# A change to a kernel

A Trainium2 kernel in raw Bass. Each change is traced through the code before it is run; then its result is given, and at the end why.

## The inputs

From the reference program:

~~~python
D_MODEL = 1024
BATCH = 1
SEQ = 512
DEPTH = 2
GDN_HEADS = 8
GDN_HEAD_DIM = 64
GDN_WIDTH = GDN_HEADS * GDN_HEAD_DIM
GDN_CONV = 4
GDN_CHUNK = 64
MLA_HEADS = 8
MLA_Q_RANK = 256
MLA_KV_RANK = 128
MLA_NOPE = 64
MLA_ROPE = 32
MLA_QK = MLA_NOPE + MLA_ROPE
MLA_V = 64
MLA_WIDTH = MLA_HEADS * MLA_V
ROPE_THETA = 10000.0
Q_BLOCK = 128
NEG_INF = -1e30
IN_SPLITS = (GDN_WIDTH, GDN_WIDTH, GDN_WIDTH, GDN_WIDTH, GDN_HEADS, GDN_HEADS, MLA_Q_RANK, MLA_KV_RANK, MLA_ROPE)
IN_COLS = sum(IN_SPLITS)
MIX_WIDTH = GDN_WIDTH + MLA_WIDTH
RWKV_HEADS = 16
RWKV_HEAD_DIM = 64
DECAY_LORA = 64
AAA_LORA = 64
GATE_LORA = 160
RWKV_GN_EPS = 64e-5
D_FF = 4 * D_MODEL
EPS = 1e-6
kernel_name = "hybrid_gdn_mla_rwkv7_adaln"
~~~

The reference program's inputs, by name, type and shape:

~~~text
x: float32 [1, 512, 1024]
c: float32 [1, 1024]
positions: int32 [1, 512]
w_mod: float32 [2, 1024, 6144]
b_mod: float32 [2, 6144]
w_in0: float32 [1, 1024, 2480]
gdn_conv_w: float32 [1, 4, 1536]
gdn_a_log: float32 [1, 8]
gdn_dt_bias: float32 [1, 8]
gdn_norm_gain: float32 [1, 64]
mla_q_norm_gain: float32 [1, 256]
mla_kv_norm_gain: float32 [1, 128]
mla_w_uq: float32 [1, 256, 768]
mla_w_ukv: float32 [1, 128, 1024]
mla_q_head_gain: float32 [1, 96]
mla_k_head_gain: float32 [1, 96]
w_out0: float32 [1, 1024, 1024]
rwkv_mu: float32 [1, 6, 1024]
rwkv_w_r: float32 [1, 1024, 1024]
rwkv_w_k: float32 [1, 1024, 1024]
rwkv_w_v: float32 [1, 1024, 1024]
rwkv_w_o: float32 [1, 1024, 1024]
rwkv_w0: float32 [1, 1024]
rwkv_w1: float32 [1, 1024, 64]
rwkv_w2: float32 [1, 64, 1024]
rwkv_a0: float32 [1, 1024]
rwkv_a1: float32 [1, 1024, 64]
rwkv_a2: float32 [1, 64, 1024]
rwkv_g1: float32 [1, 1024, 160]
rwkv_g2: float32 [1, 160, 1024]
rwkv_k_k: float32 [1, 1024]
rwkv_k_a: float32 [1, 1024]
rwkv_r_k: float32 [1, 16, 64]
rwkv_ln_gain: float32 [1, 1024]
rwkv_ln_bias: float32 [1, 1024]
w_up: float32 [2, 1024, 4096]
w_down: float32 [2, 4096, 1024]
~~~

## The kernel

This version passes the check below. Parts that the changes do not touch are left out, as marked.

~~~python
from contextlib import ExitStack
import concourse.bass as bass
from concourse import mybir
F32 = mybir.dt.float32
I32 = mybir.dt.int32
ALU = mybir.AluOpType
ACT = mybir.ActivationFunctionType
AX = mybir.AxisListType
P = 128
S = 512
D = 1024
KT = D // P
TT = S // P
C = 64
NCH = S // C
FF = 4096
FT = FF // P
GDN_W = 512
GDN_PAIRS = 4
RWKV_PAIRS = 8
HALVES = (slice(0, C), slice(C, P))
GATE_COL = 2048
DQ_COL, DKV_COL, KROPE_COL = 2064, 2320, 2448
REST = 2480 - GATE_COL
QK = 96
NOPE, ROPE, HALF = 64, 32, 16
LEVELS = 6
EPS, L2_EPS, GN_EPS = 1e-6, 1e-12, 64e-5
DECAY = 0.6065306597126334
LN_TABLE = "natural_log"
SUM_SLOTS = {False: [9], True: [3, 5, 6, 8]}
FILLS = [1] * 14
PREPS = {False: [2, 2, 2, 2, 2, 2, 2, 3, 3, 3, 3, 3, 3, 3], True: [1, 1, 0, 0, 1, 2, 1, 1, 1, 1, 2, 2, 2, 2]}
CONST_COLS = {}
_at = 0
for _name, _n in (("ident", P), ("ones", P), ("blk", P), ("istack", C), ("strictT", C), ("inclT", C),
                  ("level", LEVELS * C), ("level1T", C), ("causal", P), ("reset", S), ("invfreq", HALF),
# ... lines 38 to 40 left out
NCONST = _at
# ... lines 42 to 45 left out
def build(nc, I, out):
    with ExitStack() as ctx:
        def sb(name, shape, dt=F32):
            return ctx.enter_context(nc.sbuf_tensor(name, shape, dt))
        def sem(name):
            return ctx.enter_context(nc.semaphore(name))
        PS = ctx.enter_context(nc.psum_tensor("PS", [P, 8, S], F32))
        cst = sb("cst", [P, NCONST])
        def cc(name):
            at, n = CONST_COLS[name]
            return cst[:, at:at + n]
# ... lines 57 to 59 left out
        def level(n):
            return cc("level")[:, (n - 1) * C:n * C]
        def over_chunks(mask, n=NCH):
            return mask.unsqueeze(1).broadcast_to([P, n, C])
        def chunks(x):
            return x.rearrange("p (c t) -> p c t", c=NCH)
        def tokens(x):
            return x.rearrange("p c t -> p (c t)")
        def bank(j):
            return PS[:, j, :].rearrange("p (c t) -> p c t", c=NCH)
        def blocks2(j):
            return PS[:, j:j + 2, :].rearrange("p b (c t) -> p (b c) t", c=4)
        xT = sb("xT", [P, KT, S])
        hT = sb("hT", [P, KT, S])
        bmodT = sb("bmodT", [P, 96])
        t1T = sb("t1T", [P, T1_ROWS])
        t2T = sb("t2T", [P, T2_ROWS])
        modT = sb("modT", [P, 48])
        cond = sb("cond", [P, KT])
        cond_t = sb("cond_t", [P, 2, KT])
        sq = sb("sq", [P, 2, S])
        rs = sb("rs", [P, 2, S])
        ones1 = sb("ones1", [P, 1])
        ARENA = 40400
        arena = sb("arena", [P, ARENA])
        cursor = [0]
        def region(*shape):
            n = 1
            for x in shape:
                n *= x
            a = arena[:, cursor[0]:cursor[0] + n]
            cursor[0] += n
            assert cursor[0] <= ARENA, (cursor[0], shape)
            if len(shape) == 2:
                a = a.rearrange("p (a b) -> p a b", a=shape[0])
            if len(shape) == 3:
                a = a.rearrange("p (a b c) -> p a b c", a=shape[0], b=shape[1])
            return a
# ... lines 98 to 104 left out
        cursor[0] = 0
        mix0 = region(KT, S)
        pw = region(4, KT, P)
        EARLY_AT = cursor[0]
# ... lines 109 to 111 left out
        RB = [region(NCH, C) for _ in range(2)]
# ... lines 113 to 119 left out
        GROW_AT = cursor[0]
        ktok = [region(NCH, C) for _ in range(2)]
        RK = [region(NCH, C) for _ in range(2)]
        BROW_AT = cursor[0]
# ... lines 124 to 127 left out
        PAIR_END = cursor[0]
        Grow, Brow = (arena[:, at:at + GDN_PAIRS * S].rearrange("p (a b) -> p a b", a=GDN_PAIRS)
                      for at in (GROW_AT, BROW_AT))
        Gp = region(S)
        cb = region(3, S + 3)
        gcol, bcol, glast = region(NCH), region(NCH), region(NCH)
        gatew = region(KT, 16)
        mwring2 = region(2, KT, P)
        MACC2_AT = cursor[0]
        macc2 = region(4 * D)
        rA, rE, rB = tokens(AKs)[0:8], tokens(AKV)[0:8], tokens(WTs)[0:8]
        cursor[0] = PAIR_END
        xr, xk = region(KT, S), region(KT, S)
        lora = region(4, S)
        lw = pw[:, 3].rearrange("p k f -> p (k f)")[:, 0:4 * P].rearrange("p (a b) -> p a b", a=4)
        xv = mix0
        xx = arena[:, EARLY_AT:EARLY_AT + KT * S].rearrange("p (k s) -> p k s", k=KT)
        lw1 = arena[:, EARLY_AT + KT * S:EARLY_AT + KT * S + KT * 288].rearrange("p (k f) -> p k f", k=KT)
        cursor[0] = KT * S
        mlaw = region(KT, 416)
        assert cursor[0] <= EARLY_AT
        uq = region(2, 768)
        ukv = region(D)
# ... lines 151 to 162 left out
        prob = region(TT, S)
        probT = region(TT, S)
        negm, den, rden = region(TT), region(TT), region(TT)
        ropet = [x.rearrange("p a b -> p (a b)").rearrange("p (r t h d) -> p r t h d", r=4, t=TT, h=8)
                 for x in (prob, probT)]
        WRING_AT = cursor[0]
        assert cursor[0] <= MACC2_AT
        cursor[0] = 0
        hid = region(FT, S)
        MLP_AT = cursor[0]
        mwring1 = region(2, KT, 256)
        macc1 = region(6 * D)
        assert cursor[0] <= WRING_AT
        cursor[0] = WRING_AT
        wring = region(2, KT, 256)
        assert cursor[0] <= MACC2_AT
        cursor[0] = MLP_AT
        xout = region(2, D)
        tabs_landed, x_landed, cst_landed = sem("tabs_landed"), sem("x_landed"), sem("cst_landed")
        tabs_T, tabs_ready, x_T, x_ready = sem("tabs_T"), sem("tabs_ready"), sem("x_T"), sem("x_ready")
        cond_tanh, cond_ready = sem("cond_tanh"), sem("cond_ready")
        mw_landed = [sem("mw0_landed"), sem("mw1_landed")]
        pmw_landed = [sem("pmw0_landed"), sem("pmw1_landed")]
        lw1_landed = sem("lw1_landed")
        mw_used = sem("mw_used")
        macc_ready, mod_summed, mod_ready = sem("macc_ready"), sem("mod_summed"), sem("mod_ready")
        vec, act_, pool_ = sem("vec_steps"), sem("act_steps"), sem("pool_steps")
        sq_ready, sq_used, rstd_ready, h_ready = (
            sem("sq_ready"), sem("sq_used"), sem("rstd_ready"), sem("h_ready"))
        w_landed = [sem("w0_landed"), sem("w1_landed")]
        w_used, tile_out, tile_taken = sem("w_used"), sem("tile_out"), sem("tile_taken")
        gw_landed, rows_out, rows_t, rows_e, rows_l, rows_done, rows_bc, gates_ready = (
            sem("gw_landed"), sem("rows_out"), sem("rows_t"), sem("rows_e"), sem("rows_l"), sem("rows_done"),
            sem("rows_bc"), sem("gates_ready"))
        pw_landed = [sem(f"pw{j}_landed") for j in range(4)]
        lw_landed, low_out, proj_out, proj_act, proj_vec = (
# ... lines 199 to 229 left out
        class Steps:
            def __init__(self, eng, sem_):
                self.eng, self.sem, self.n, self.off = eng, sem_, 0, 0
            def __call__(self, ins):
                self.n += 1
                ins.then_inc(self.sem, 1)
                self.eng.wait_ge(self.sem, self.off + self.n)
            def tell(self, ins, sem_, value):
                ins.then_inc(sem_, 1)
                self.eng.wait_ge(sem_, value)
            def loop(self, count, steps, body):
                start = self.n
                with self.eng.Fori(0, count) as i:
                    self.off = i * steps
                    body(i)
                assert self.n - start == steps, f"the loop has {self.n - start} steps"
                self.off, self.n = 0, start + count * steps
        small8 = sb("small8", [8, 4])
        posT = sb("posT", [P, TT])
        gate_cols = sb("gate_cols", [P, KT])
        tmp_r = sq
        one = cc("eps")[:, 3:4]
        BLK = {"o0": 0, "up0": 4, "down0": 20, "o1": 36, "up1": 40, "down1": 56}
        TIL = {"o0": 0, "up0": 8, "down0": 40, "o1": 48, "up1": 56, "down1": 88}
        X_DONE = [None, 4 + 8, 4 + 48, 4 + 56]
        SHIFT, SCALE, GATE = (0, 24), (8, 32), (16, 40)
        def rotate(do, eng, a, x):
            tt = eng.tensor_tensor
            flat = x.rearrange("p t h d -> p (t h) d")
            do(tt(flat, flat, ssh[:, a].unsqueeze(2).broadcast_to([P, TT * 8, QK]), ALU.mult))
            do(tt(flat, flat, gains[:, a].unsqueeze(1).broadcast_to([P, TT * 8, QK]), ALU.mult))
            x1, x2 = x[:, :, :, NOPE:NOPE + HALF], x[:, :, :, NOPE + HALF:QK]
            cos, sin = (trig[:, :, b].unsqueeze(2).broadcast_to([P, TT, 8, HALF]) for b in range(2))
            for r, (y, f) in enumerate(((x1, cos), (x2, sin), (x2, cos), (x1, sin))):
                do(tt(ropet[a][:, r], y, f, ALU.mult))
            do(tt(x1, ropet[a][:, 0], ropet[a][:, 1], ALU.subtract))
            do(tt(x2, ropet[a][:, 2], ropet[a][:, 3], ALU.add))
        block = ctx.enter_context(nc.Block())
        @block.sync
        def _(sp):
            sp.dma_start(cst[:], I["const"][:, :]).then_inc(cst_landed, 16)
            def table(dst, src):
                sp.dma_start(dst, src).then_inc(tabs_landed, 16)
# ... lines 273 to 289 left out
            with sp.Fori(0, 4) as i:
                for s in range(2):
                    sp.wait_ge(mw_used, i * 2 + s + 1)
                    sp.dma_start(mwring[:, s], wm[:, :, bass.ds(i * 512 + s * 256, 256)]).then_inc(mw_landed[s], 16)
            win = I["w_in0"][0].rearrange("(k p) n -> p k n", p=P)
            sp.wait_ge(mod_ready, 1)
            sp.wait_ge(x_ready, KT)
            sp.dma_start(gatew, win[:, :, GATE_COL:GATE_COL + 16]).then_inc(gw_landed, 16)
# ... lines 298 to 308 left out
            def stream(name, wv, rows):
                b = BLK[name]
                n = wv.shape[2] // 256 * rows
                per = 2 * rows
                with sp.Fori(0, n // per) as i:
                    for s in range(per):
                        sp.wait_ge(w_used, i * per + b + s + 1)
                        r, col = s % rows, s // rows
                        sp.dma_start(wring[:, s % 2],
                                     wv[:, r * KT:(r + 1) * KT, bass.ds(i * 512 + col * 256, 256)]
                                     ).then_inc(w_landed[s % 2], 16)
            def view(w):
                return w.rearrange("(k p) n -> p k n", p=P)
            sp.wait_ge(macc_ready, 2)
            stream("o0", view(I["w_out0"][0]), 1)
            stream("up0", view(I["w_up"][0]), 1)
            stream("down0", view(I["w_down"][0]), 4)
            sp.wait_ge(tile_taken, 4 + 48)
            for name, a, n in (("rwkv_w1", 0, 64), ("rwkv_a1", 64, 64), ("rwkv_g1", 128, 160)):
                sp.dma_start(lw1[:, :, a:a + n], view(I[name][0])).then_inc(lw1_landed, 16)
            wp = [view(I[n][0]) for n in ("rwkv_w_r", "rwkv_w_k", "rwkv_w_v")]
            with sp.Fori(0, RWKV_PAIRS) as i:
                for j in range(3):
# ... lines 332 to 347 left out
        def _(pe):
            def mm(o, l, r, first=True, last=True):
                return pe.matmul(o, l, r, start=first, stop=last)
            def heads(o, l, r, c, first=True, last=True):
                for h in HALVES:
                    m = mm(o[h, c], l[h, c], r[h, c], first, last)
                return m
            def turned(o, src, by=None):
                for c in range(NCH):
                    for h in HALVES:
                        m = mm(o[h, c], src[h, c], istack[h] if by is None else by[h, c])
                return m
# ... lines 360 to 366 left out
            for k in range(KT):
                if k >= 2:
                    pe.wait_ge(x_ready, k - 1)
                for t in range(TT):
                    m = pe.transpose(PS[:, 4 + k % 2, t * P:(t + 1) * P], xtok[:, t, k * P:(k + 1) * P], ident)
                m.then_inc(x_T, 1)
            def mod_sums(acc, n, phase):
                pe.wait_ge(macc_ready, phase + 1)
                for j in range(n):
                    m = mm(PS[:, 7, j:j + 1], acc[:, j * P:(j + 1) * P], ones1[:])
                m.then_inc(mod_summed, 1)
            def norm_sums(idx):
                for k in range(KT):
                    pe.wait_ge(sq_ready, idx * KT + k + 1)
                    m = mm(PS[:, 6, :], ones, sq[:, k % 2], k == 0, k == KT - 1)
                    m.then_inc(sq_used, 1)
            norm_sums(0)
            mod_sums(macc, 16, 0)
            pe.wait_ge(gw_landed, 16)
            for j in range(2):
# ... lines 387 to 390 left out
            def projection(pair, j, src, landed, taken):
                for k in range(KT):
                    if k == 0:
                        pe.wait_ge(pw_landed[j], landed)
                        if taken is not None:
                            pe.wait_ge(proj_act, taken)
                    m = mm(PS[:, 6 + j % 2, :], pw[:, j, k], src[:, k], k == 0, k == KT - 1)
                    if k == KT - 1:
                        m.then_inc(proj_out, 1)
                    yield
# ... lines 401 to 413 left out
            def decayed(n, rw):
                pe.wait_ge(r1_ready, n)
                pe.wait_ge(fm_ready, 12 + (n - GDN_PAIRS) * 3 if rw else n * 3)
                for j, k in enumerate((S2, S3) if rw else (kf,)):
                    for c in range(NCH):
                        m = heads(blocks2(2 * j), chunks(k), R1.rearrange("p c a t -> p c (a t)"), c)
                m.then_inc(a_out, 1)
            def outputs(n, rw):
                k = n % 2
                pe.wait_ge(us_ready, 7 * n)
                pe.wait_ge(query_ready, n)
                for c in range(NCH):
                    for h in HALVES:
                        o = bank(4)[h, c]
                        mm(o, Hs[h, c], chunks(query_k[k])[h, c], True, False)
                        m = mm(o, U[h, c], RB[k][h, c], False, not rw)
                        if rw:
                            m = mm(o, Vs[k][h, c], RK[k][h, c], False, True)
                m.then_inc(y_out, 1)
            def post_sum(value, j, b):
                pe.wait_ge(post_sq, value)
                mm(PS[:, b, :], blk, sq[:, j]).then_inc(post_ss, 1)
# ... lines 436 to 506 left out
            def second_half(m, base, rw, count, fill):
# ... lines 508 to 531 left out
                if coming:
# ... lines 533 to 535 left out
                    turned(bank(2), chunks(vf)).then_inc(vs_out, 1)
                    turned(bank(3), chunks(S2 if rw else tmp), dgate if rw else None).then_inc(btok_out, 1)
                    fill(1)
                    if rw:
# ... lines 540 to 565 left out
                    def fill(k, source=early):
                        for _ in range(k):
                            next(source, None)
# ... lines 569 to 573 left out
            def gdn_sums(i):
                pe.wait_ge(head_sq, i * 2 + 2)
                for j in range(2):
                    m = mm(PS[:, 4 + j, :], blk, sq[:, j])
                m.then_inc(head_ss, 1)
                yield
            def spread_gates():
                pe.wait_ge(rows_done, 1)
                for p in range(GDN_PAIRS):
                    if p == GDN_PAIRS - 1:
                        pe.wait_ge(gates_ready, 1)
                    for j, src in enumerate((rA, rB)):
                        m = mm(PS[:, 2 * (p % 3) + j, :], cc("headsel")[0:8, p * P:(p + 1) * P], src)
                    if p >= GDN_PAIRS - 2:
                        m.then_inc(rows_bc, 1)
                pe.wait_ge(gates_ready, 2)
            pairs(GDN_PAIRS, 0, False, gdn_sums, [hT] * 4, spread_gates)
            pe.wait_ge(mlaw_landed, 16)
# ... lines 592 to 619 left out
            def turn_qk(hd):
                pe.wait_ge(hslice, hd)
                for t in range(TT):
                    pe.transpose(PS[0:QK, 0, t * P:(t + 1) * P], qh[:, t], ident)
                for t in range(TT):
                    m = pe.transpose(PS[0:QK, 1, t * P:(t + 1) * P], kh[:, t], ident)
                m.then_inc(qkT_out, 1)
            def scores(hd):
                pe.wait_ge(qkT_ready, hd)
                for t in range(TT):
                    mm(PS[:, 2 + t, 0:(t + 1) * P], qhT[0:QK, t * P:(t + 1) * P],
                       khT[0:QK, 0:(t + 1) * P]).then_inc(score_out, 1)
# ... lines 632 to 643 left out
                    if follow:
                        scores(hd + 1)
                    for kt in range(TT):
                        m = mm(PS[a * C:(a + 1) * C, 6 + a, kt * P:S], vh[a][:, kt], probT[:, kt, kt * P:S],
                               kt == 0, kt == TT - 1)
                    m.then_inc(o_out, 1)
            mod_sums(macc2, 32, 1)
            pe.wait_ge(mod_ready, 2)
            turn_qk(1)
            scores(1)
            with pe.Fori(0, 3) as i:
                attend(i, False)
            attend(3, True)
            pe.wait_ge(o_ready, 8)
            def tile(j, src, first, last, base, slot, mt, ready):
                for k in range(KT):
                    if ready is not None:
                        pe.wait_ge(h_ready, ready + k + 1)
                    m = mm(PS[:, j, :], wring[:, slot, k, mt * P:(mt + 1) * P], src[:, base + k],
                           first and k == 0, last and k == KT - 1)
                return m
            def stream(name, src, n, rows, ready=None):
                b, t0 = BLK[name], TIL[name]
                per = 2 * rows
                with pe.Fori(0, n // per) as i:
                    for s in range(per):
                        slot, r = s % 2, s % rows
                        pe.wait_ge(w_landed[slot], (i * (per // 2) + (b + s - slot) // 2 + 1) * 16)
                        for mt in range(2):
                            t = (s // rows) * 2 + mt
                            if r == 0:
                                pe.wait_ge(tile_taken, i * 4 + t0 + t + 1)
                            m = tile(t, src, r == 0, r == rows - 1, r * KT, slot, mt, ready)
                            if mt == 1 and r < rows - 1:
                                m.then_inc(w_used, 1)
                            elif r == rows - 1:
                                m.then_inc(tile_out, 1)
                        if r == rows - 1:
                            mm(PS[0:1, 7, 0:1], ones1[:], ones1[:]).then_inc(w_used, 1)
            stream("o0", mix0, 4, 1)
            norm_sums(1)
            stream("up0", hT, 16, 1, ready=KT)
            pe.wait_ge(tile_taken, 4 + 40)
            stream("down0", hid, 16, 4)
            mod_sums(macc1, 48, 2)
            norm_sums(2)
            pe.wait_ge(lw1_landed, 16 * 3)
            for j, (src, a, m_) in enumerate(((xr, 0, 64), (xk, 64, 64), (xv, 128, P), (xv, 256, 32))):
                for k in range(KT):
                    if j < 3:
                        pe.wait_ge(xmix_ready, j * KT + k + 1)
# ... lines 695 to 717 left out
            stream("up1", hT, 16, 1, ready=3 * KT)
            pe.wait_ge(tile_taken, 4 + 88)
            stream("down1", hid, 16, 4)
            pe.wait_ge(tile_taken, 4 + 96)
            for t in range(TT):
                for hf in range(2):
# ... lines 724 to 730 left out
        def _(dve):
            do = Steps(dve, vec)
            tt, ts, stt = dve.tensor_tensor, dve.tensor_scalar, dve.scalar_tensor_tensor
            dve.memset(ones1[:], 1.0).then_inc(tile_taken, 4)
            dve.wait_ge(tile_taken, 4)
            dve.memset(ones1[:], 1.0).then_inc(w_used, 2)
            dve.wait_ge(w_used, 2)
            dve.memset(ones1[:], 1.0).then_inc(mw_used, 2)
            dve.wait_ge(mw_used, 2)
            dve.memset(ones1[:], 1.0).then_inc(proj_out, 4)
            dve.wait_ge(proj_out, 4)
            dve.memset(ones1[:], 1.0).then_inc(low_out, 3)
            dve.wait_ge(low_out, 3)
            dve.memset(ones1[:], 1.0).then_inc(o_out, 1)
            dve.wait_ge(o_out, 1)
            dve.wait_ge(tabs_landed, 16 * 18)
# ... lines 747 to 756 left out
            do(stt(cond[:], cond_t[:, 1], 1.0, cond_t[:, 0], ALU.add, ALU.mult))
            do.tell(dve.tensor_copy(cond_t[:, 0], cond[:]), cond_ready, 1)
            def mod_block(i):
                for s in range(2):
                    dve.wait_ge(mw_landed[s], i * 16 + 16)
                    do(ts(mblk[:, s], mwring[:, s, 0], cond[:, 0:1], None, ALU.mult))
                    for k in range(1, KT - 1):
                        do(stt(mblk[:, s], mwring[:, s, k], cond[:, k:k + 1], mblk[:, s], ALU.mult, ALU.add))
                    do.tell(stt(macc[:, bass.ds(i * 512 + s * 256, 256)], mwring[:, s, KT - 1], cond[:, KT - 1:KT],
                                mblk[:, s], ALU.mult, ALU.add), mw_used, i * 2 + s + 3)
            do.loop(4, 14, mod_block)
            do.tell(dve.tensor_copy(cond_t[:, 0], cond[:]), macc_ready, 1)
            def mod_finish(layer, phase, a, b):
                dve.wait_ge(mod_summed, phase + 1)
                do(tt(modT[:, a:b], PS[:, 7, 0:b - a], bmodT[:, layer * 48 + a:layer * 48 + b], ALU.add))
                for g in SCALE:
                    if a <= g < b:
                        do(ts(modT[:, g:g + KT], modT[:, g:g + KT], 1.0, None, ALU.add))
                do.tell(dve.tensor_copy(cond_t[:, 0], cond[:]), mod_ready, phase + 1)
            def norm(idx):
                half = idx % 2
                dve.wait_ge(rstd_ready, idx + 1)
                for k in range(KT):
                    do.tell(stt(hT[:, k], xT[:, k], modT[:, SCALE[half] + k:SCALE[half] + k + 1], rs[:, 0],
                                ALU.mult, ALU.mult), hx_ready, idx * KT + k + 1)
            mod_finish(0, 0, 0, 16)
            do.tell(dve.memset(cb[:], 0.0), cb_zeroed, 1)
            norm(0)
            rC = tmp[0:8]
            dve.wait_ge(rows_out, 2)
            do(ts(rA, PS[0:8, 0, :], small8[:, 0:1], None, ALU.add))
            do.tell(stt(rE, rA, -1.0, rA, ALU.mult, ALU.min), rows_e, 1)
            dve.wait_ge(rows_l, 2)
            do(ts(rA, rA, 0.0, None, ALU.max))
            do(tt(rA, rA, rE, ALU.add))
            do(ts(rC, rA, small8[:, 2:3], -1.0, ALU.mult, ALU.mult))
            do(dve.tensor_tensor_scan(rA, reset[0:8, :], rC, 0.0, ALU.mult, ALU.add))
            do.tell(ts(rB, rB, 0.5, 0.5, ALU.mult, ALU.add), rows_done, 1)
            dve.wait_ge(gates_ready, 2)
            do(dve.memset(Hs[:, 0], 0.0))
            def inverse_steps(n, rw):
                q0, t0 = 5 * (n - 1), 6 * (n - 1)
                for lv in range(2, LEVELS + 1):
                    q = q0 + lv - 1
                    dve.wait_ge(p_out, q)
                    do.tell(tt(Pst, bank(1), over_chunks(level(lv)), ALU.mult), ps_ready, q)
                    yield
                    if lv < LEVELS:
                        dve.wait_ge(x_out, 4 * (n - 1) + lv - 1)
                        do.tell(tt(Xs, Xs, bank(2), ALU.add), xs_ready, q + 1)
                    dve.wait_ge(q_out, q)
                    do.tell(tt(XTs, XTs, bank(3), ALU.add), xt_ready, t0 + lv)
                    yield
            def state_steps(n):
                for c in range(NCH - 1):
                    dve.wait_ge(dh_out, 7 * (n - 1) + c + 1)
                    do.tell(stt(Hs[:, c + 1], Hs[:, c], egC[n % 3][:, c:c + 1], PS[:, 0, (c % 2) * C:(c % 2 + 1) * C],
                                ALU.mult, ALU.add), hs_ready, 7 * (n - 1) + c + 1)
                    yield
                    dve.wait_ge(w_out, 7 * (n - 1) + c + 1)
                    do.tell(tt(U[:, c + 1], U[:, c + 1], PS[:, 0, P + (c % 2) * C:P + (c % 2 + 1) * C], ALU.add),
                            us_ready, 7 * (n - 1) + c + 1)
                    yield
# ... lines 820 to 865 left out
            def pairs(count, base, rw, prepare, centre, settle):
                for m in range(-2, count):
                    first_half(m, base, rw, count, prepare, settle)
                    second_half(m, base, rw, count, centre)
                first_half(count, base, rw, count, prepare, settle)
            def silu(x, t):
                return stt(x, t, 1.0, x, ALU.add, ALU.mult)
            def gdn_prepare(i):
# ... lines 874 to 910 left out
                yield
                dve.wait_ge(gates_ready, n + 2)
                do.tell(tt(tmp, kf, S2, ALU.mult), fm_ready, i * 3 + 2)
                yield
# ... lines 915 to 925 left out
            def gdn_settle(i):
                dve.wait_ge(post_rs, i + 1)
                do(tt(mix0[:, i], PS[:, 4, :], rs[:, 0], ALU.mult))
                do.tell(stt(mix0[:, i], mix0[:, i], t2T[:, 59:60], zf[(i + 1) % 3], ALU.mult, ALU.mult), mix_ready, i + 1)
            pairs(GDN_PAIRS, 0, False, gdn_prepare, lambda i: None, gdn_settle)
            TWO_PI = 6.283185307179586
# ... lines 932 to 938 left out
            MAGIC = 12582912.0
# ... lines 940 to 966 left out
                    if (t, a) != (TT - 1, 1):
                        do(ins)
            do.tell(ins, ssh_ready, 1)
            dve.wait_ge(rsh_ready, 1)
            rotate(do, dve, 0, qall)
            do.tell(dve.tensor_copy(cond_t[:, 0], cond[:]), heads_ready, 1)
            mod_finish(0, 1, 16, 48)
            def softmax(at, hd):
                for t in range(TT):
                    dve.wait_ge(score_out, at + t + 1)
                    sc = PS[:, 2 + t, 0:(t + 1) * P]
                    do(tt(PS[:, 2 + t, t * P:(t + 1) * P], PS[:, 2 + t, t * P:(t + 1) * P], causal, ALU.add))
                    do(dve.tensor_reduce(negm[:, t:t + 1], sc, AX.X, ALU.max))
                    do.tell(ts(negm[:, t:t + 1], negm[:, t:t + 1], -float(QK) ** -0.5, None, ALU.mult),
                            max_ready, at + t + 1)
                for t in range(TT):
                    dve.wait_ge(exp_ready, at + t + 1)
                    do(dve.reciprocal(rden[:, t:t + 1], den[:, t:t + 1]))
                    ins = ts(prob[:, t, 0:(t + 1) * P], prob[:, t, 0:(t + 1) * P], rden[:, t:t + 1], None, ALU.mult)
                    if t == TT - 1:
                        do.tell(ins, prob_ready, hd)
                    else:
                        do(ins)
            def attend(i, last=False):
                for a in range(2):
                    hd = i * 2 + a + 1
                    if not (last and a == 1):
                        softmax(i * 8 + a * 4 + 4, hd + 1)
                    dve.wait_ge(o_out, hd + 1)
                    do.tell(dve.tensor_copy(mix0[a * C:(a + 1) * C, i + 4], PS[a * C:(a + 1) * C, 6 + a, :]),
                            o_ready, hd)
            softmax(0, 1)
            do.loop(3, 30, attend)
            attend(3, True)
            def residual(name, n, gate):
                def body(i):
                    for j in range(4):
                        dve.wait_ge(tile_out, i * 4 + TIL[name] + j + 1)
                        x = xT[:, i * 4 + j]
                        do.tell(stt(x, PS[:, j, :], gate_cols[:, bass.ds(i * 4 + j, 1)], x, ALU.mult, ALU.add),
                                tile_taken, i * 4 + TIL[name] + j + 5)
                do(dve.tensor_copy(gate_cols[:], modT[:, gate:gate + KT]))
                do.loop(n // 4, 0, body)
            def relu2(name):
                def body(i):
                    for j in range(4):
                        dve.wait_ge(tile_out, i * 4 + TIL[name] + j + 1)
                        do(ts(tmp_r[:, j % 2], PS[:, j, :], 0.0, None, ALU.max))
                        do.tell(tt(hid[:, i * 4 + j], tmp_r[:, j % 2], PS[:, j, :], ALU.mult),
                                tile_taken, i * 4 + TIL[name] + j + 5)
                do.loop(FT // 4, 4, body)
            residual("o0", KT, GATE[0])
            norm(1)
            relu2("up0")
            residual("down0", KT, GATE[1])
            mod_finish(1, 2, 0, 48)
            norm(2)
            dve.wait_ge(h_ready, 3 * KT)
            do(ts(xx[:, :, 0:1], hT[:, :, 0:1], -1.0, None, ALU.mult))
            for k in range(KT):
                do(tt(xx[:, k, 1:S], hT[:, k, 0:S - 1], hT[:, k, 1:S], ALU.subtract))
            for q, (j, x) in enumerate(((1, xr), (4, xk), (5, xv), (0, xr), (2, xk), (3, xv))):
                if q >= 3:
                    dve.wait_ge(lora_out, (1, 2, 4)[q - 3])
                for k in range(KT):
                    col = t1T[:, j * KT + k:j * KT + k + 1]
                    do.tell(stt(x[:, k], xx[:, k], col, hT[:, k], ALU.mult, ALU.add), xmix_ready, q * KT + k + 1)
            dve.wait_ge(lora_ready, 2)
            for j, r in ((2, P), (3, 32)):
# ... lines 1036 to 1039 left out
            def rwkv_prepare(i):
# ... lines 1041 to 1068 left out
                yield
                dve.wait_ge(gates_ready, GDN_PAIRS + 2 + i + 1)
                do(tt(dgate, over_chunks(istack), egC[n % 3].unsqueeze(2).broadcast_to([P, NCH, C]), ALU.mult))
                yield
# ... lines 1073 to 1081 left out
            def rwkv_centre(i):
                dve.wait_ge(post_ss, 4 + i * 2 + 1)
                do(stt(post, PS[:, 5, :], -1.0 / C, sq[:, 0], ALU.mult, ALU.add))
                do.tell(tt(sq[:, 1], post, post, ALU.mult), post_sq, 4 + i * 2 + 2)
            def rwkv_settle(i):
                n = i + GDN_PAIRS + 1
                dve.wait_ge(post_rs, n)
                do(tt(post, post, rs[:, 1], ALU.mult))
                do(ts(post, post, t1T[:, T1["ln_g"] + i:T1["ln_g"] + i + 1], t1T[:, T1["ln_b"] + i:T1["ln_b"] + i + 1],
                      ALU.mult, ALU.add))
                do(tt(post, post, bonus[n % 3], ALU.add))
                do.tell(tt(hT[:, i], post, zf[n % 3], ALU.mult), mix_ready, n)
# ... lines 1094 to 1099 left out
        def _(act):
# ... lines 1101 to 1107 left out
            def rsqrt(o, ps, scale, eps, sem_, value):
                do(fn(o, ps, ACT.Ln, scale=scale, bias=eps))
                do.tell(fn(o, o, ACT.Exp, scale=-0.5), sem_, value)
            def norm(idx):
                act.preload_act_table_set(LN_TABLE)
                for k in range(KT):
                    if idx:
                        act.wait_ge(tile_taken, X_DONE[idx] - KT + k + 1)
                    if k >= 2:
                        act.wait_ge(sq_used, idx * KT + k - 1)
                    do.tell(fn(sq[:, k % 2], xT[:, k], ACT.Square), sq_ready, idx * KT + k + 1)
                act.wait_ge(sq_used, idx * KT + KT)
                rsqrt(rs[:, 0], PS[:, 6, :], 1.0 / D, eps6, rstd_ready, idx + 1)
                for k in range(KT):
                    act.wait_ge(hx_ready, idx * KT + k + 1)
                    at = SHIFT[idx % 2] + k
                    do.tell(fn(hT[:, k], hT[:, k], ACT.Identity, bias=modT[:, at:at + 1]), h_ready, idx * KT + k + 1)
# ... lines 1125 to 1130 left out
            for p in range(GDN_PAIRS):
                act.wait_ge(rows_bc, 2 if p == GDN_PAIRS - 1 else 1)
                ins = fn(Grow[:, p], PS[:, 2 * (p % 3), :], ACT.Copy)
                do(ins)
# ... lines 1135 to 1139 left out
            def first_half(m, base, rw, count, copies, prepare, settle):
                n = m + base + 1
                if 0 <= m + 2 < count:
                    copies(m + 2, 2)
                if 1 <= m <= count:
                    act.preload_act_table_set(LN_TABLE)
                    settle(m - 1)
                if 0 <= m + 2 < count:
                    prepare(m + 2)
                if 0 <= m + 1 < count and rw:
                    act.wait_ge(akv_out, n + 1 - GDN_PAIRS)
                    do.tell(fn(AKV, bank(2), ACT.Copy), akv_ready, n + 1)
# ... lines 1152 to 1181 left out
            def pairs(count, base, rw, copies, prepare, square, settle):
                copies(0, 0)
                copies(0, 1)
                for m in range(-2, count):
                    first_half(m, base, rw, count, copies, prepare, settle)
                    second_half(m, base, rw, count, copies, square)
                first_half(count, base, rw, count, copies, prepare, settle)
            def gdn_copy(pair_, j):
                act.wait_ge(proj_out, pair_ * 4 + j + 5)
                do.tell(fn(cb[:, j, 3:3 + S], PS[:, 6 + j % 2, :], ACT.Copy), proj_act, pair_ * 5 + j + 1)
# ... lines 1192 to 1215 left out
            def gdn_square(i):
                do.tell(fn(sq[:, 0], PS[:, 4, :], ACT.Square), post_sq, i + 1)
            def gdn_settle(i):
                act.wait_ge(post_ss, i + 1)
                rsqrt(rs[:, 0], PS[:, 5, :], 1.0 / C, eps6, post_rs, i + 1)
# ... lines 1221 to 1249 left out
            def copy_qk(hd):
                act.wait_ge(qkT_out, hd)
                do(fn(qhT[0:QK], PS[0:QK, 0, :], ACT.Copy))
                do.tell(fn(khT[0:QK], PS[0:QK, 1, :], ACT.Copy), qkT_ready, hd)
            def exponentials(at):
                for t in range(TT):
                    act.wait_ge(max_ready, at + t + 1)
                    do.tell(fn(prob[:, t, 0:(t + 1) * P], PS[:, 2 + t, 0:(t + 1) * P], ACT.Exp,
                               bias=negm[:, t:t + 1], scale=float(QK) ** -0.5, accum_out=den[:, t:t + 1]),
                            exp_ready, at + t + 1)
# ... lines 1260 to 1286 left out
            def rwkv_copy(pair_, j):
                act.wait_ge(proj_out, 20 + pair_ * 3 + j + 1)
                if pair_:
                    act.wait_ge(r1_ready, pair_ + GDN_PAIRS)
                if pair_ and j == 2:
                    act.wait_ge(vs_out, pair_ + GDN_PAIRS)
                do.tell(fn((qf, kf, vf)[j], PS[:, 6 + j % 2, :], ACT.Copy), proj_act, 20 + pair_ * 6 + j + 1)
# ... lines 1294 to 1312 left out
            def rwkv_settle(i):
                act.wait_ge(post_ss, 4 + i * 2 + 2)
                rsqrt(rs[:, 1], PS[:, 4, :], 1.0 / C, epsgn, post_rs, i + GDN_PAIRS + 1)
# ... lines 1316 to 1323 left out
        @block.gpsimd
        def _(pool):
            do = Steps(pool, pool_)
            def copy(dst, src):
                pool.wait_ge(cst_landed, 16)
                return pool.tensor_copy(dst, src)
            pool.wait_ge(gates_ready, 2)
            def modulation(wm, i, blocks, first, ring, acc, fills, width):
                step = blocks * width
                def fetch(b):
                    col = bass.ds(i * step + first + b * width, width)
                    pool.dma_start(ring[:, b % 2], wm[:, :, col]).then_inc(pmw_landed[b % 2], 16)
                fetch(0)
                fetch(1)
                for b in range(blocks):
                    pool.wait_ge(pmw_landed[b % 2], i * (8 * blocks) + 16 * (fills + b // 2 + 1))
                    w = ring[:, b % 2]
                    do(pool.tensor_tensor(w, w, cond[:].unsqueeze(2).broadcast_to([P, KT, width]), ALU.mult))
                    do(pool.tensor_tensor(w[:, 0:4], w[:, 0:4], w[:, 4:8], ALU.add))
                    do(pool.tensor_tensor(w[:, 0:2], w[:, 0:2], w[:, 2:4], ALU.add))
                    do(pool.tensor_tensor(acc[:, bass.ds(i * step + b * width, width)], w[:, 0], w[:, 1], ALU.add))
                    if b + 2 < blocks:
                        fetch(b + 2)
            def view(layer):
                return I["w_mod"][layer].rearrange("(k p) n -> p k n", p=P)
            do.loop(GDN_PAIRS, 32, lambda i: modulation(view(0), i, 8, 2048, mwring2, macc2, 0, P))
            do.tell(pool.memset(mwring2[:, 0, 0], 0.0), macc_ready, 2)
            pool.wait_ge(rsh_ready, 1)
            rotate(do, pool, 1, kall)
            pool.wait_ge(heads_ready, 1)
            def slices(hd, slot):
                do(copy(qh, qall[:, :, hd - 1]))
                do(copy(kh, kall[:, :, hd - 1]))
                do.tell(copy(vh[slot], vall[:, :, hd - 1]), hslice, hd)
            def next_slices(i, last=False):
                for a in range(2):
                    hd = i * 2 + a + 1
                    if not (last and a == 1):
                        pool.wait_ge(qkT_out, hd)
                        pool.wait_ge(o_out, hd)
                        slices(hd + 1, 1 - a)
            slices(1, 0)
            do.loop(3, 4, next_slices)
            next_slices(3, True)
            pool.wait_ge(mod_ready, 2)
            pool.wait_ge(tile_taken, 4 + 8)
            do.loop(6, 16, lambda i: modulation(view(1), i, 4, 0, mwring1, macc1, 16, 256))
            do.tell(pool.memset(mwring1[:, 0, 0], 0.0), macc_ready, 3)
def constants():
    import numpy as np
    t = np.zeros((P, NCONST), np.float32)
    def put(name, a):
        at, n = CONST_COLS[name]
        t[:a.shape[0], at:at + n] = a
    j, i = np.meshgrid(np.arange(P) % C, np.arange(C), indexing="ij")
    put("ident", np.eye(P))
    put("ones", np.ones((P, P)))
    put("blk", np.kron(np.eye(2), np.ones((C, C))))
    put("istack", j == i)
    put("strictT", j < i)
    put("inclT", j <= i)
    def doubling(r, c, n):
        return (r >> n == c >> n) & ((r >> (n - 1)) % 2 == 1) & ((c >> (n - 1)) % 2 == 0)
    put("level", np.concatenate([doubling(j, i, n) for n in range(1, LEVELS + 1)], 1))
    put("level1T", doubling(i, j, 1))
    a, b = np.meshgrid(np.arange(P), np.arange(P), indexing="ij")
    put("causal", np.where(b <= a, 0.0, -1e30))
    put("reset", np.tile((np.arange(S) % C != 0).astype(np.float32), (P, 1)))
    put("invfreq", np.tile(np.float32(10000.0) ** (-np.arange(0, ROPE, 2, dtype=np.float32) / ROPE), (P, 1)))
    heads = np.zeros((8, GDN_PAIRS * P))
    for h in range(8):
        heads[h, h * C:(h + 1) * C] = 1
    put("headsel", heads)
    put("eps", np.tile(np.array([EPS, L2_EPS, GN_EPS, 1.0]), (P, 1)))
    return t
def kernel(**inputs):
# ... lines 1400 to 1405 left out
    for name, a in dict(inputs, const=constants()).items():
        a = _np.ascontiguousarray(a)
        arrays[f"in_{name}_dram"] = a
        args[name] = nc.dram_tensor(f"in_{name}_dram", a.shape, _mybir.dt.from_np(a.dtype), kind="ExternalInput").ap()
    out = nc.dram_tensor("out_0_dram", (1, S, D), F32, kind="ExternalOutput").ap()
# ... lines 1411 to 1414 left out
~~~

## The check

Each version is built for the chip and then run in the instruction-level simulator with its race detector on. The run must end, and the outputs must be finite and agree with the reference within bounds. A version can fail by a data race, a semaphore race, a deadlock, NaN or inf, wrong values, a read of memory that it has not written, or a refusal by the build. The simulator fills memory that was never written with NaN and refuses most reads of bytes that still belong to an earlier tile.

## Change 1, to the kernel above

~~~diff
--- before.py
+++ after.py
@@ -28,6 +28,9 @@
 EPS, L2_EPS, GN_EPS = 1e-6, 1e-12, 64e-5
 DECAY = 0.6065306597126334
 LN_TABLE = "natural_log"
+RING2_PAD = 459
+LAYER0_REST, EARLY_BLOCKS, O0_BLOCKS = 16, 7, 5
+REST_PARTS = ((16, 30), (30, 40), (40, 48))
 SUM_SLOTS = {False: [9], True: [3, 5, 6, 8]}
 FILLS = [1] * 14
 PREPS = {False: [2, 2, 2, 2, 2, 2, 2, 3, 3, 3, 3, 3, 3, 3], True: [1, 1, 0, 0, 1, 2, 1, 1, 1, 1, 2, 2, 2, 2]}
@@ -132,9 +135,11 @@
         cb = region(3, S + 3)
         gcol, bcol, glast = region(NCH), region(NCH), region(NCH)
         gatew = region(KT, 16)
-        mwring2 = region(2, KT, P)
+        cursor[0] += RING2_PAD
+        mwring2 = [region(KT, 256), None]
         MACC2_AT = cursor[0]
         macc2 = region(4 * D)
+        mwring2[1] = region(KT, 256)
         rA, rE, rB = tokens(AKs)[0:8], tokens(AKV)[0:8], tokens(WTs)[0:8]
         cursor[0] = PAIR_END
         xr, xk = region(KT, S), region(KT, S)
@@ -166,7 +171,7 @@
         ropet = [x.rearrange("p a b -> p (a b)").rearrange("p (r t h d) -> p r t h d", r=4, t=TT, h=8)
                  for x in (prob, probT)]
         WRING_AT = cursor[0]
-        assert cursor[0] <= MACC2_AT
+        assert cursor[0] <= MACC2_AT - KT * 256
         cursor[0] = 0
         hid = region(FT, S)
         MLP_AT = cursor[0]
@@ -175,7 +180,7 @@
         assert cursor[0] <= WRING_AT
         cursor[0] = WRING_AT
         wring = region(2, KT, 256)
-        assert cursor[0] <= MACC2_AT
+        assert cursor[0] <= MACC2_AT - KT * 256, (cursor[0], MACC2_AT)
         cursor[0] = MLP_AT
         xout = region(2, D)
         tabs_landed, x_landed, cst_landed = sem("tabs_landed"), sem("x_landed"), sem("cst_landed")
@@ -184,7 +189,8 @@
         mw_landed = [sem("mw0_landed"), sem("mw1_landed")]
         pmw_landed = [sem("pmw0_landed"), sem("pmw1_landed")]
         lw1_landed = sem("lw1_landed")
-        mw_used = sem("mw_used")
+        mw_used, rest_used = sem("mw_used"), sem("rest_used")
+        rest_landed = [sem("rest0_landed"), sem("rest1_landed")]
         macc_ready, mod_summed, mod_ready = sem("macc_ready"), sem("mod_summed"), sem("mod_ready")
         vec, act_, pool_ = sem("vec_steps"), sem("act_steps"), sem("pool_steps")
         sq_ready, sq_used, rstd_ready, h_ready = (
@@ -319,7 +325,6 @@
                                      ).then_inc(w_landed[s % 2], 16)
             def view(w):
                 return w.rearrange("(k p) n -> p k n", p=P)
-            sp.wait_ge(macc_ready, 2)
             stream("o0", view(I["w_out0"][0]), 1)
             stream("up0", view(I["w_up"][0]), 1)
             stream("down0", view(I["w_down"][0]), 4)
@@ -370,10 +375,10 @@
                 for t in range(TT):
                     m = pe.transpose(PS[:, 4 + k % 2, t * P:(t + 1) * P], xtok[:, t, k * P:(k + 1) * P], ident)
                 m.then_inc(x_T, 1)
-            def mod_sums(acc, n, phase):
+            def mod_sums(acc, n, phase, b=7):
                 pe.wait_ge(macc_ready, phase + 1)
                 for j in range(n):
-                    m = mm(PS[:, 7, j:j + 1], acc[:, j * P:(j + 1) * P], ones1[:])
+                    m = mm(PS[:, b, j:j + 1], acc[:, j * P:(j + 1) * P], ones1[:])
                 m.then_inc(mod_summed, 1)
             def norm_sums(idx):
                 for k in range(KT):
@@ -647,7 +652,10 @@
                         m = mm(PS[a * C:(a + 1) * C, 6 + a, kt * P:S], vh[a][:, kt], probT[:, kt, kt * P:S],
                                kt == 0, kt == TT - 1)
                     m.then_inc(o_out, 1)
-            mod_sums(macc2, 32, 1)
+            def rest_sums(part):
+                a, b = REST_PARTS[part]
+                mod_sums(macc2[:, (a - 16) * P:(b - 16) * P], b - a, part + 1, 5 if part else 7)
+            rest_sums(0)
             pe.wait_ge(mod_ready, 2)
             turn_qk(1)
             scores(1)
@@ -681,11 +689,13 @@
                         if r == rows - 1:
                             mm(PS[0:1, 7, 0:1], ones1[:], ones1[:]).then_inc(w_used, 1)
             stream("o0", mix0, 4, 1)
+            rest_sums(1)
             norm_sums(1)
             stream("up0", hT, 16, 1, ready=KT)
             pe.wait_ge(tile_taken, 4 + 40)
+            rest_sums(2)
             stream("down0", hid, 16, 4)
-            mod_sums(macc1, 48, 2)
+            mod_sums(macc1, 48, 4)
             norm_sums(2)
             pe.wait_ge(lw1_landed, 16 * 3)
             for j, (src, a, m_) in enumerate(((xr, 0, 64), (xk, 64, 64), (xv, 128, P), (xv, 256, 32))):
@@ -766,9 +776,9 @@
                                 mblk[:, s], ALU.mult, ALU.add), mw_used, i * 2 + s + 3)
             do.loop(4, 14, mod_block)
             do.tell(dve.tensor_copy(cond_t[:, 0], cond[:]), macc_ready, 1)
-            def mod_finish(layer, phase, a, b):
+            def mod_finish(layer, phase, a, b, at=7):
                 dve.wait_ge(mod_summed, phase + 1)
-                do(tt(modT[:, a:b], PS[:, 7, 0:b - a], bmodT[:, layer * 48 + a:layer * 48 + b], ALU.add))
+                do(tt(modT[:, a:b], PS[:, at, 0:b - a], bmodT[:, layer * 48 + a:layer * 48 + b], ALU.add))
                 for g in SCALE:
                     if a <= g < b:
                         do(ts(modT[:, g:g + KT], modT[:, g:g + KT], 1.0, None, ALU.add))
@@ -779,9 +789,20 @@
                 for k in range(KT):
                     do.tell(stt(hT[:, k], xT[:, k], modT[:, SCALE[half] + k:SCALE[half] + k + 1], rs[:, 0],
                                 ALU.mult, ALU.mult), hx_ready, idx * KT + k + 1)
+            def rest_block(b, done=None):
+                dve.wait_ge(rest_landed[b % 2], 16 * (b // 2 + 1))
+                w, o = mwring2[b % 2], macc2[:, b * 256:(b + 1) * 256]
+                do(ts(o, w[:, 0], cond[:, 0:1], None, ALU.mult))
+                for k in range(1, KT - 1):
+                    do(stt(o, w[:, k], cond[:, k:k + 1], o, ALU.mult, ALU.add))
+                do.tell(stt(o, w[:, KT - 1], cond[:, KT - 1:KT], o, ALU.mult, ALU.add), rest_used, b + 1)
+                if done is not None:
+                    do.tell(dve.tensor_copy(cond_t[:, 0], cond[:]), macc_ready, done)
             mod_finish(0, 0, 0, 16)
+            norm(0)
             do.tell(dve.memset(cb[:], 0.0), cb_zeroed, 1)
-            norm(0)
+            for b in range(3):
+                rest_block(b)
             rC = tmp[0:8]
             dve.wait_ge(rows_out, 2)
             do(ts(rA, PS[0:8, 0, :], small8[:, 0:1], None, ALU.add))
@@ -792,6 +813,8 @@
             do(ts(rC, rA, small8[:, 2:3], -1.0, ALU.mult, ALU.mult))
             do(dve.tensor_tensor_scan(rA, reset[0:8, :], rC, 0.0, ALU.mult, ALU.add))
             do.tell(ts(rB, rB, 0.5, 0.5, ALU.mult, ALU.add), rows_done, 1)
+            for b in range(3, EARLY_BLOCKS):
+                rest_block(b, 2 if b == EARLY_BLOCKS - 1 else None)
             dve.wait_ge(gates_ready, 2)
             do(dve.memset(Hs[:, 0], 0.0))
             def inverse_steps(n, rw):
@@ -970,7 +993,7 @@
             dve.wait_ge(rsh_ready, 1)
             rotate(do, dve, 0, qall)
             do.tell(dve.tensor_copy(cond_t[:, 0], cond[:]), heads_ready, 1)
-            mod_finish(0, 1, 16, 48)
+            mod_finish(0, 1, *REST_PARTS[0])
             def softmax(at, hd):
                 for t in range(TT):
                     dve.wait_ge(score_out, at + t + 1)
@@ -1015,11 +1038,25 @@
                         do.tell(tt(hid[:, i * 4 + j], tmp_r[:, j % 2], PS[:, j, :], ALU.mult),
                                 tile_taken, i * 4 + TIL[name] + j + 5)
                 do.loop(FT // 4, 4, body)
-            residual("o0", KT, GATE[0])
+            do(dve.tensor_copy(gate_cols[:], modT[:, GATE[0]:GATE[0] + KT]))
+            for j in range(KT):
+                dve.wait_ge(tile_out, TIL["o0"] + j + 1)
+                do.tell(stt(xT[:, j], PS[:, j % 4, :], gate_cols[:, j:j + 1], xT[:, j], ALU.mult, ALU.add),
+                        tile_taken, TIL["o0"] + j + 5)
+                if j < O0_BLOCKS:
+                    rest_block(EARLY_BLOCKS + j, 3 if j == O0_BLOCKS - 1 else None)
+            mod_finish(0, 2, *REST_PARTS[1], at=5)
             norm(1)
-            relu2("up0")
+            for j in range(FT):
+                dve.wait_ge(tile_out, TIL["up0"] + j + 1)
+                do(ts(tmp_r[:, j % 2], PS[:, j % 4, :], 0.0, None, ALU.max))
+                do.tell(tt(hid[:, j], tmp_r[:, j % 2], PS[:, j % 4, :], ALU.mult), tile_taken, TIL["up0"] + j + 5)
+                if j in (2, 5, 8, 11):
+                    b = EARLY_BLOCKS + O0_BLOCKS + (j - 2) // 3
+                    rest_block(b, 4 if b == LAYER0_REST - 1 else None)
+            mod_finish(0, 3, *REST_PARTS[2], at=5)
             residual("down0", KT, GATE[1])
-            mod_finish(1, 2, 0, 48)
+            mod_finish(1, 4, 0, 48)
             norm(2)
             dve.wait_ge(h_ready, 3 * KT)
             do(ts(xx[:, :, 0:1], hT[:, :, 0:1], -1.0, None, ALU.mult))
@@ -1327,7 +1364,14 @@
             def copy(dst, src):
                 pool.wait_ge(cst_landed, 16)
                 return pool.tensor_copy(dst, src)
-            pool.wait_ge(gates_ready, 2)
+            def rest_fetch(b):
+                if b >= 2:
+                    pool.wait_ge(rest_used, b - 1)
+                pool.dma_start(mwring2[b % 2], I["w_mod"][0].rearrange("(k p) n -> p k n", p=P)
+                               [:, :, 2048 + b * 256:2048 + (b + 1) * 256]).then_inc(rest_landed[b % 2], 16)
+            pool.wait_ge(mw_used, 8)
+            for b in range(EARLY_BLOCKS + 2):
+                rest_fetch(b)
             def modulation(wm, i, blocks, first, ring, acc, fills, width):
                 step = blocks * width
                 def fetch(b):
@@ -1346,8 +1390,6 @@
                         fetch(b + 2)
             def view(layer):
                 return I["w_mod"][layer].rearrange("(k p) n -> p k n", p=P)
-            do.loop(GDN_PAIRS, 32, lambda i: modulation(view(0), i, 8, 2048, mwring2, macc2, 0, P))
-            do.tell(pool.memset(mwring2[:, 0, 0], 0.0), macc_ready, 2)
             pool.wait_ge(rsh_ready, 1)
             rotate(do, pool, 1, kall)
             pool.wait_ge(heads_ready, 1)
@@ -1365,10 +1407,13 @@
             slices(1, 0)
             do.loop(3, 4, next_slices)
             next_slices(3, True)
+            for b in range(EARLY_BLOCKS + 2, LAYER0_REST):
+                rest_fetch(b)
             pool.wait_ge(mod_ready, 2)
             pool.wait_ge(tile_taken, 4 + 8)
-            do.loop(6, 16, lambda i: modulation(view(1), i, 4, 0, mwring1, macc1, 16, 256))
-            do.tell(pool.memset(mwring1[:, 0, 0], 0.0), macc_ready, 3)
+            do.loop(6, 16, lambda i: modulation(view(1), i, 4, 0, mwring1, macc1, 0, 256))
+            pool.wait_ge(mod_ready, 4)
+            do.tell(pool.memset(mwring1[:, 0, 0], 0.0), macc_ready, 5)
 def constants():
     import numpy as np
     t = np.zeros((P, NCONST), np.float32)
~~~

### Trace

1. Hunks in order.
- Constants: pad 459; splits 16/7/5; tile parts (16,30), (30,40), (40,48).
- Arena: `mwring2` becomes two [8,256] buffers, one on each side of `macc2`; two space asserts tighten.
- Semaphores: `rest_used` and `rest_landed[2]` are added.
- SP: `wait_ge(macc_ready, 2)` before stream "o0" goes.
- PE: `mod_sums` takes a bank; three `rest_sums` on banks 7, 5, 5; the layer 1 phase moves from 2 to 4.
- DVE: `mod_finish` takes a bank; `rest_block` is new; the `cb` memset moves after `norm(0)`; "o0" and "up0" are unrolled with blocks inside.
- Pool: `rest_fetch` replaces the layer 0 modulation loop; `fills` goes from 16 to 0; `macc_ready` becomes 5.

2. Do the parts cover the columns? A block is 256 columns, two tiles. Seven blocks give 14 tiles (16 to 30), five give 10 (30 to 40), four give 8 (40 to 48). Sixteen blocks fill 4096 = `4 * D` columns of `macc2`. The DMA reads 2048 + b*256, ending at 6144, which is 48 tiles. `macc2[:, (a - 16) * P:(b - 16) * P]` selects 0:1792, 1792:3072 and 3072:4096, matching the block ends 7, 12 and 16.

3. Is the scale +1 still applied once over a whole slice? `if a <= g < b` with g in 8, 32: part 0 has neither, part 1 has 32 and 32:40 lies inside it, part 2 has none. The o0 gate 16:24 is in part 0; shift 24:32 is in parts 0 and 1, both finished before `norm(1)`; gate 40:48 is finished before `residual("down0")`. The values are in place.

4. Ring trips. `rest_fetch(b)` for b >= 2 waits `rest_used >= b - 1`, reached by block b-2, the last user of slot b%2. Block 0 waits `rest_landed[0] >= 16`, block 1 waits slot 1 at 16, block 8 waits slot 0 at 80, and block 15 waits slot 1 at 128. Each slot has one DMA in flight, and the full 16 is awaited; the Trainium skill (DMA: Bandwidth & Descriptors) asks for one semaphore per in-flight slot and only the full count as proof of landing. That closes both the write-before-read and reuse questions.

5. Can the ring deadlock? Pool issues fetches 0 to 8 first; fetch 8 needs `rest_used` 7, after block 6, which DVE runs before `wait_ge(gates_ready, 2)`. Blocks 0 to 2 need only Pool. Pool then goes through rotation and slices, and issues 9 to 15. DVE's block 7, at o0 j=0, already has its data. Fetch 9 waits for 8, block 7. Fetch 11 waits for 10, block 9 at j=2. Fetch 15 waits for 14, block 13 at up0 j=5; block 15 runs at j=11. Pool's slice loop needs only attention, which DVE has finished issuing before o0. No cycle appears.

6. PE against DVE in o0 and up0. PE finishes eight o0 tiles, needing `tile_taken` up to 8; DVE tells j+5, up to 12. `rest_sums(1)` needs `macc_ready` 3, told at j=4, block 11. DVE continues through j=7, then waits `mod_summed` 3. Next, `norm_sums(1)` runs. For up0, DVE waits `tile_out` 8+j+1 and tells 13+j; the last is 44, exactly PE's `4 + 40`. `rest_sums(2)` needs `macc_ready` 4 from j=11, already past. The order is consistent.

7. Shared counts. `macc_ready`: DVE tells 1, 2, 3, 4; Pool's 5 follows `wait_ge(mod_ready, 4)`, itself after DVE's 4 and `mod_summed` 4. Could 5 overtake 4? That wait excludes it. `mod_ready` runs 1 to 5 on DVE alone, and `mod_summed` 1 to 5 on PE alone. Pool's first `pmw_landed` wait is now 0 + 16*(0+0+1) = 16, right because layer 0 no longer uses these semaphores; per trip i adds 32, two fills per slot. `mw_used >= 8` is safe for its waiter: it starts at 2 and DVE alone raises it to 10.

8. PSUM. Why bank 5? Streams write banks 0 to 3 and a dummy into 7; norms use 6. Bank 5 last served attention, and PE waited `o_ready` 8 before o0. `rest_sums(1)` writes columns 0 to 9; DVE reads after `mod_summed` 3. `rest_sums(2)` overwrites only after `macc_ready` 4, later in DVE order than that read. Part 0 on bank 7 is held by `pe.wait_ge(mod_ready, 2)`. Each matmul is a single start and stop; the PSUM page says `first_mm` clears bits and not data, so neighbouring columns survive.

9. Arena. From `PAIR_END`: Gp 512, cb 1545, small columns 24, gatew 128, pad 459, so `mwring2[0]` starts at `PAIR_END` + 2668 and `macc2` at +4716. The end is +10860, which must be at most 40400. Lines 113 to 127 are partly left out, so the total cannot be formed. The old ring also held 2048 words, so growth is 459 before `macc2` and 2048 after.

10. The removed SP wait: what did it protect? `wring` may formerly have run up to `MACC2_AT`, over the old ring still in use by Pool. The new assert `cursor[0] <= MACC2_AT - KT * 256` ends `wring` at or before `mwring2[0]`. The removed Pool chain began at `gates_ready` 2 and never ordered later GDN accesses; SP's own waits on them are left out. Overlap with the ring closes by the assert.

11. The early Pool fetch: does it land on start-up staging? The first fetches now precede `gates_ready` 2. `hid`, `mwring1` and `macc1` make `WRING_AT` >= 26624, so the ring starts at or above 30720. The staging regions, lines 98 to 104, are left out; `cursor[0] = 0` restarts allocation right after them. Their extent is unseen and stays a residual doubt. `xr`, `xk` and `lora` overlay the ring only after `norm(2)`, long after DVE's block 15 and PE's `rest_sums(2)`.

12. The moved memset: `cb_zeroed` now follows `norm(0)`. ACT's norm supplies `rstd_ready`; a wait on `cb_zeroed` ahead of that would hang. ACT's visible `cb` writer is `gdn_copy`, called from `pairs`; its exact wait is left out. New DVE operands are [P,256] SBUF tensors with [P,1] scalars, all from partition 0, and each in-place step is awaited by `do`, which meets the VectorE page's warning about same-engine read after write.

13. No visible fault was found. The riskiest new access is the ring DMA beside `wring` without SP's wait; the tightened assert closes it, and `rest_used` closes reuse. Remaining doubt lies in the unseen staging layout and space total. The forecast is a pass.

Verdict before the run: it passes the check (chance of passing: 83 in 100).

### Result

The version passed the check. It also gave the right result on a Trainium2 chip.

## Why change 1 passed

A near version failed with a semaphore race:

~~~text
SemaphoreRace: DVE (I-9850) waits for semaphore $111 pmw0_landed >= 128, which can be met by Pool (I-13360) (incremented it to 128) and also by Pool (I-13376) (incremented it to 144): on hardware the wait may pass after either.
~~~

From that version to this one (the hunks that bear on the fault; 5 others are left out):

~~~diff
--- before.py
+++ after.py
@@ -191,4 +191,5 @@
         lw1_landed = sem("lw1_landed")
         mw_used, rest_used = sem("mw_used"), sem("rest_used")
+        rest_landed = [sem("rest0_landed"), sem("rest1_landed")]
         macc_ready, mod_summed, mod_ready = sem("macc_ready"), sem("mod_summed"), sem("mod_ready")
         vec, act_, pool_ = sem("vec_steps"), sem("act_steps"), sem("pool_steps")
@@ -790,5 +791,5 @@
                                 ALU.mult, ALU.mult), hx_ready, idx * KT + k + 1)
             def rest_block(b, done=None):
-                dve.wait_ge(pmw_landed[b % 2], 16 * (b // 2 + 1))
+                dve.wait_ge(rest_landed[b % 2], 16 * (b // 2 + 1))
                 w, o = mwring2[b % 2], macc2[:, b * 256:(b + 1) * 256]
                 do(ts(o, w[:, 0], cond[:, 0:1], None, ALU.mult))
@@ -1368,5 +1369,5 @@
                     pool.wait_ge(rest_used, b - 1)
                 pool.dma_start(mwring2[b % 2], I["w_mod"][0].rearrange("(k p) n -> p k n", p=P)
-                               [:, :, 2048 + b * 256:2048 + (b + 1) * 256]).then_inc(pmw_landed[b % 2], 16)
+                               [:, :, 2048 + b * 256:2048 + (b + 1) * 256]).then_inc(rest_landed[b % 2], 16)
             pool.wait_ge(mw_used, 8)
             for b in range(EARLY_BLOCKS + 2):
@@ -1411,5 +1412,6 @@
             pool.wait_ge(mod_ready, 2)
             pool.wait_ge(tile_taken, 4 + 8)
-            do.loop(6, 16, lambda i: modulation(view(1), i, 4, 0, mwring1, macc1, 8, 256))
+            do.loop(6, 16, lambda i: modulation(view(1), i, 4, 0, mwring1, macc1, 0, 256))
+            pool.wait_ge(mod_ready, 4)
             do.tell(pool.memset(mwring1[:, 0, 0], 0.0), macc_ready, 5)
 def constants():
~~~

The easiest place to break is the handover on Pool from the layer 0 fetches to the layer 1 ring. `rest_fetch(15)` waits only for `rest_used` 14, which block 13 tells at up0 j=5. Pool can then enter `modulation`, already past `mod_ready` 2 and `tile_taken` 12, and issue `fetch(0)`, while DVE reaches block 14 only at j=8.

In the near version both rings counted on `pmw_landed`. Block 14 waits 16 * (14 // 2 + 1) = 128. Fetch 14 brings slot 0 to 128, and layer 1's first fetch, by this count Pool I-13376, to 144. The message names this pair for DVE's wait on `pmw0_landed >= 128`. Its rule for these DMA fetches is that an increment that the wait did not count must be ordered after the wait or after the increments that the wait counted; layer 1's first fetch is ordered after neither. The Trainium skill's DMA page supports this: increments of two DMAs in flight mix on a shared semaphore.

The line that keeps it right is `rest_landed = [sem("rest0_landed"), sem("rest1_landed")]`, used in `rest_block` and `rest_fetch`. Within one slot, `pool.wait_ge(rest_used, b - 1)` keeps fetch b behind block b - 2, and no further increment follows fetch 14 or 15. Layer 1 restarts with `fills` 0. What the bank 5 move and `pool.wait_ge(mod_ready, 4)` would each prevent alone is not run.

The trace in hindsight. The forecast was right. Step 7 decided it: layer 0 "no longer uses these semaphores", so the first `pmw_landed` wait is 16. Step 4 settled the new pair, one fill in flight per slot. Recounted and right: `rest_used` b-1, block 15 at 128, `tile_taken` 44, ring at +2668, `macc2` at +4716, end +10860. Step 13 ranked the `wring` overlap highest, whereas the near run failed at the handover that step 7 had closed. Steps 9, 11 and 12 rested partly on left-out lines: the space total, the staging extent and ACT's wait on `cb_zeroed`. The result settles these for the simulator, and the correct chip run is separate evidence.

To carry over. When a DMA ring is handed from one loop to another, check whether the next loop's first fetch can raise the same semaphore before the last consumer has waited, without being ordered after the increments that this wait counts. If it can, give each ring its own semaphores and recount the fill offsets.
